# A change to a kernel

A Trainium2 kernel in Tile for eight cores. Each change is traced through the code before it is run; then its result is given, and at the end why.

## The inputs

From the reference program:

~~~python
D_MODEL = 1024
BATCH = 1
SEQ = 256
DEPTH = 2
MEM_LEN = 256
EPS = 1e-6
D_FF = 2816
CONV_WIDTH = 3
CONV_CH = D_MODEL // 2
SWA_HEADS = 8
SWA_KV_HEADS = 2
SWA_HEAD_DIM = 64
WINDOW = 128
MOBA_HEADS = 8
MOBA_KV_HEADS = 4
MOBA_HEAD_DIM = D_MODEL // MOBA_HEADS
MOBA_BLOCK = 256
MOBA_TOPK = 3
MOBA_Q_CHUNK = 16
REL_BUCKETS = 32
REL_MAX_DIST = 128
REL_HEADS = SWA_HEADS
XA_HEADS = 4
XA_HEAD_DIM = 128
XA_W = XA_HEADS * XA_HEAD_DIM
N_EVEN = (DEPTH + 1) // 2
N_ODD = DEPTH // 2
SWA_Q_W = SWA_HEADS * SWA_HEAD_DIM
SWA_KV_W = SWA_KV_HEADS * SWA_HEAD_DIM
EVEN_IN = 3 * CONV_CH + SWA_Q_W + 2 * SWA_KV_W
EVEN_MIX = CONV_CH + SWA_Q_W
MOBA_Q_W = MOBA_HEADS * MOBA_HEAD_DIM
MOBA_KV_W = MOBA_KV_HEADS * MOBA_HEAD_DIM
ODD_IN = MOBA_Q_W + 2 * MOBA_KV_W
kernel_name = 'hybrid_shortconv_swa_moba_macaron'
_drawn_inputs = setup_float32
def setup_float32(seed: int = 0) -> dict:
    key = jax.random.key(0)
    ks = jax.random.split(key, 32)
    f32 = jnp.float32
    def w(k, shape, fan_in):
        return jax.random.normal(k, shape, f32) * fan_in ** -0.5
    def gain(k, shape):
        return 1.0 + 0.02 * jax.random.normal(k, shape, f32)
    return {
        'x': jax.random.normal(ks[0], (BATCH, SEQ, D_MODEL), f32),
        'mem': jax.random.normal(ks[1], (BATCH, MEM_LEN, D_MODEL), f32),
        'ffn1_norm': gain(ks[2], (DEPTH, D_MODEL)),
        'ffn1_w_gate': w(ks[3], (DEPTH, D_MODEL, D_FF), D_MODEL),
        'ffn1_w_up': w(ks[4], (DEPTH, D_MODEL, D_FF), D_MODEL),
        'ffn1_w_down': w(ks[5], (DEPTH, D_FF, D_MODEL), D_FF),
        'mix_norm': gain(ks[6], (DEPTH, D_MODEL)),
        'ev_w_in': w(ks[7], (N_EVEN, D_MODEL, EVEN_IN), D_MODEL),
        'ev_conv_w': w(ks[8], (N_EVEN, CONV_WIDTH, CONV_CH), CONV_WIDTH),
        'ev_sinks': 0.5 * jax.random.normal(ks[9], (N_EVEN, SWA_HEADS), f32),
        'ev_w_out': w(ks[10], (N_EVEN, EVEN_MIX, D_MODEL), EVEN_MIX),
        'od_w_in': w(ks[11], (N_ODD, D_MODEL, ODD_IN), D_MODEL),
        'od_w_out': w(ks[12], (N_ODD, MOBA_Q_W, D_MODEL), MOBA_Q_W),
        'rel_bias': 0.2 * jax.random.normal(ks[13], (REL_BUCKETS, REL_HEADS), f32),
        'xa_norm': gain(ks[14], (DEPTH, D_MODEL)),
        'xa_w_q': w(ks[15], (DEPTH, D_MODEL, XA_W), D_MODEL),
        'xa_w_kv': w(ks[16], (DEPTH, D_MODEL, 2 * XA_W), D_MODEL),
        'xa_w_o': w(ks[17], (DEPTH, XA_W, D_MODEL), XA_W),
        'mem_norm': gain(ks[18], (D_MODEL,)),
        'ffn2_norm': gain(ks[19], (DEPTH, D_MODEL)),
        'ffn2_w_gate': w(ks[20], (DEPTH, D_MODEL, D_FF), D_MODEL),
        'ffn2_w_up': w(ks[21], (DEPTH, D_MODEL, D_FF), D_MODEL),
        'ffn2_w_down': w(ks[22], (DEPTH, D_FF, D_MODEL), D_FF),
        'final_norm': gain(ks[23], (D_MODEL,)),
    }
def setup_float32(seed=0):
    import zlib
    import numpy as np
    out = dict(_drawn_inputs(seed))
    spreads = {}
    factors = {'ffn1_norm': 4.157,
     'ev_sinks': 5.402,
     'xa_norm': 8.0,
     'mem_norm': 8.0,
     'ffn2_norm': 6.158,
     'final_norm': 2.901}
    for name, (base, spread) in spreads.items():
        noise = np.random.default_rng([zlib.crc32(name.encode()), seed]).standard_normal(out[name].shape)
        drawn = base * np.exp(spread * noise) if base else spread * noise
        out[name] = __import__('jax').numpy.asarray(drawn.astype(out[name].dtype))
    for name, factor in factors.items():
        out[name] = (out[name] * factor).astype(out[name].dtype)
    return out
def setup_inputs():
    return {k: jnp.asarray(v).astype(jnp.bfloat16) for k, v in setup_float32(0).items()}
~~~

## The kernel

This version passes the check below.

~~~python
import math
import ml_dtypes
import numpy as np
import concourse.bass as bass
from concourse import mybir
DT = mybir.dt.bfloat16
F32 = mybir.dt.float32
HF = mybir.dt.float16
ALU = mybir.AluOpType
ACTF = mybir.ActivationFunctionType
BF = ml_dtypes.bfloat16
ORDER = ""
LOG = []
FILL = 1.0
EIGHT = ("core_a", "core_b", "hbm")
GROUPS = [list(range(8))]
D, FF, KD, TOK, NG = 1024, 352, 8, 16, 2
FC = ((0, 128), (128, 128), (256, 96))
EPS = 1e-6
NEG = -1e30
def input_shard_spec():
    return {
        "ffn1_w_gate": (None, None, EIGHT),
        "ffn1_w_up": (None, None, EIGHT),
        "ffn1_w_down": (None, EIGHT, None),
        "ffn2_w_gate": (None, None, EIGHT),
        "ffn2_w_up": (None, None, EIGHT),
        "ffn2_w_down": (None, EIGHT, None),
        "ev_conv_w": (None, None, EIGHT),
        "ev_sinks": (None, EIGHT),
        "rel_bias": (None, EIGHT),
        "xa_w_kv": (None, None, EIGHT),
        "od_w_out": (None, EIGHT, None),
    }
def _rel_bucket(n):
    n = max(n, 0)
    if n < 16:
        return n
    big = 16 + int(np.float32(np.log(np.float32(n) / np.float32(16))) / np.float32(math.log(8.0)) * np.float32(16))
    return min(big, 31)
def _consts():
    ident = np.eye(128, dtype=np.float32)
    onehot = np.zeros((32, 384), np.float32)
    for col in range(384):
        onehot[_rel_bucket(255 - col), col] = 1.0
    dist = np.arange(128)[:, None] + 128 - np.arange(256)[None, :]
    swa = np.where((dist >= 0) & (dist < 128), 0.0, NEG).astype(np.float32)
    causal = np.where(dist >= 0, 0.0, NEG).astype(np.float32)
    masks = np.concatenate([swa, causal], axis=1).astype(BF)
    return ident.astype(BF), masks, onehot.astype(BF)
def kernel(tc, ins, outs):
    nc = tc.nc
    out = outs[0]
    PE, V, A, P, SP = nc.tensor, nc.vector, nc.scalar, nc.gpsimd, nc.sync
    pid = nc.sync.partition_id()
    ident_np, masks_np, onehot_np = _consts()
    ident_d = nc.inline_tensor(ident_np, name="ident_consts")
    masks_d = nc.inline_tensor(masks_np, name="mask_consts")
    onehot_d = nc.inline_tensor(onehot_np, name="onehot_consts")
    A.preload_act_table_set("natural_log_exp_and_others")
    from contextlib import ExitStack
    ctx = ExitStack()
    wp = ctx.enter_context(tc.sbuf_pool(name="weights", bufs=1))
    cp = ctx.enter_context(tc.sbuf_pool(name="consts", bufs=1))
    wk = ctx.enter_context(tc.sbuf_pool(name="work", bufs=1))
    ps_g = ctx.enter_context(tc.psum_pool(name="ps_g", bufs=1))
    ps_dn = ctx.enter_context(tc.psum_pool(name="ps_dn", bufs=1))
    def bank(which, g, shape, dtype=F32):
        return ps_g.tile(shape, dtype, name=f"b{which}{g}", tag=f"b{which}{g}")
    def work(g, name, shape, dtype=F32):
        return wk.tile(shape, dtype, name=name, tag=f"{name}{g}")
    identt = cp.tile([128, 128], DT, name="identt")
    ident = identt[:]
    masks = cp.tile([128, 512], DT, name="masks")
    mask_s, mask_c = masks[:, 0:256], masks[:, 256:512]
    dram = ctx.enter_context(tc.tile_pool(name="dram", bufs=1, space=bass.MemoryType.DRAM))
    bias_d = dram.tile([128, 384], DT, name="bias_d")
    onehot = cp.tile([32, 384], DT, name="onehot")
    table = cp.tile([32, 1], DT, name="table")
    ones = cp.tile([128, 128], DT, name="ones")
    xmin = cp.tile([64, D], DT, name="xmin")
    xin, min_ = xmin[0:32, :], xmin[32:64, :]
    gstage = cp.tile([83, 128], DT, name="gstage")
    gains = cp.tile([128, 83], F32, name="gains")
    sink_bf = cp.tile([128, 1], DT, name="sink_bf")
    sink = cp.tile([128, 1], F32, name="sink")
    nsink = cp.tile([128, 1], F32, name="nsink")
    xres = [cp.tile([128, KD, TOK], F32, name=f"xres{g}") for g in range(NG)]
    bias_s = cp.tile([128, 256], F32, name="bias_s")
    bias_c = cp.tile([128, 256], F32, name="bias_c")
    wg, wu, wd = {}, {}, {}
    for f in range(4):
        wg[f] = wp.tile([128, KD, FF], DT, name=f"wg{f}", tag=f"wg{f % 2}")
        wu[f] = wp.tile([128, KD, FF], DT, name=f"wu{f}", tag=f"wu{f % 2}")
        wd[f] = wp.tile([128, 3, D], DT, name=f"wd{f}", tag=f"wd{f % 2}")
    ev_in = wp.tile([128, KD, 384], DT, name="ev_in")
    od_in = wp.tile([128, KD, 384], DT, name="od_in")
    w_out = [wp.tile([128, D], DT, name=f"w_out{l}") for l in range(2)]
    xq = [wp.tile([128, KD, 512], DT, name=f"xq{l}", tag="xq") for l in range(2)]
    xo = [wp.tile([128, 4, D], DT, name=f"xo{l}", tag="xo") for l in range(2)]
    wkv = [wp.tile([128, KD, 128], DT, name=f"wkv{l}", tag="wkv") for l in range(2)]
    cb = ctx.enter_context(tc.sbuf_pool(name="coll", bufs=1))
    ag_all = [cb.tile([128, 8, 2, KD, TOK], HF, name=f"ag{g}") for g in range(NG)]
    ag = [t[:, 0:4].rearrange("p a j k t -> p (a j) k t") for t in ag_all]
    fin = [t[:, 4:8].rearrange("p a j k t -> p (a j k t)").bitcast(DT) for t in ag_all]
    rcv_f = [cb.tile([128, D], F32, name=f"rcvf{g}") for g in range(NG)]
    mem_ag = cb.tile([128, 8, 2, KD, 32], HF, name="mem_ag")
    kv_ag = [cb.tile([128, 8, 2 - l, 256], HF, name=f"kv_ag{l}") for l in range(2)]
    vx = [cb.tile([128, 2, 4, 128], HF, name=f"vx{l}") for l in range(2)]
    def kp(ap):
        return ap.rearrange("(k p) c -> p k c", p=128)
    def load_gu(f):
        n = "ffn1" if f % 2 == 0 else "ffn2"
        l = f // 2
        r = []
        for t, s in ((wg[f], ins[n + "_w_gate"]), (wu[f], ins[n + "_w_up"])):
            for h in range(2):
                r.append(lambda t=t, s=s, h=h: SP.dma_start(
                    out=t[:, 4 * h:4 * h + 4, :], in_=kp(s[l, 512 * h:512 * h + 512, :])))
        return [(0.36, d) for d in (r[0], r[2], r[1], r[3])]
    def load_d(f):
        n = "ffn1" if f % 2 == 0 else "ffn2"
        s = ins[n + "_w_down"]
        l = f // 2
        return [
            (0.52, lambda: SP.dma_start(out=wd[f][:, 0:2, :], in_=kp(s[l, 0:256, :]))),
            (0.2, lambda: SP.dma_start(out=wd[f][0:96, 2, :], in_=s[l, 256:352, :])),
        ]
    def dyn(dst, lo, src, start, width):
        return width / 512, lambda: SP.dma_start(out=dst[:, :, lo:lo + width], in_=kp(src[0, :, bass.ds(start, width)]))
    kv4 = (pid // 4) * 64
    kv2 = (pid // 2) * 128
    evw, odw = ins["ev_w_in"], ins["od_w_in"]
    load_ev = [dyn(ev_in, 64 * j, evw, pid * 64 + 512 * j, 64) for j in (2, 3)]
    load_ev += [dyn(ev_in, 256 + 64 * j, evw, kv4 + 2048 + 128 * j, 64) for j in range(2)]
    load_ev += [dyn(ev_in, 64 * j, evw, pid * 64 + 512 * j, 64) for j in (0, 1)]
    load_od = [dyn(od_in, 0, odw, pid * 128, 128)]
    load_od += [dyn(od_in, 128 + 128 * j, odw, kv2 + 1024 + 512 * j, 128) for j in range(2)]
    evo, odo = ins["ev_w_out"], ins["od_w_out"]
    load_evo = [
        (0.13, lambda q=q: SP.dma_start(out=w_out[0][64 * q:64 * q + 64, :], in_=evo[0, bass.ds(pid * 64 + 512 * q, 64), :]))
        for q in range(2)
    ]
    load_odo = [(0.26, lambda: SP.dma_start(out=w_out[1][:], in_=odo[0]))]
    def rows(dst, src, n):
        return [
            (n * src.shape[1] / 4096, lambda k=k: SP.dma_start(out=dst[:, k:k + n, :], in_=kp(src[128 * k:128 * k + 128 * n, :])))
            for k in range(0, src.shape[0] // 128, n)
        ]
    def load_xq(l):
        return rows(xq[l], ins["xa_w_q"][l], 4)
    def load_xo(l):
        return rows(xo[l], ins["xa_w_o"][l], 2)
    def load_kv(l):
        return rows(wkv[l], ins["xa_w_kv"][l], 8)
    queue = load_d(0) + [(0.13, lambda: SP.dma_start(out=masks[:], in_=masks_d[:, :]))] + load_kv(0) + load_ev + load_evo + load_xq(0) + load_xo(0)
    queue += load_gu(1) + load_d(1)
    queue += load_kv(1) + load_gu(2) + load_d(2) + load_od + load_odo + load_xq(1) + load_xo(1)
    queue += load_gu(3) + load_d(3)
    def after(d, first):
        tc.add_manual_dep(
            d.ins, first.ins.name,
            mybir.DependencyInfo(mybir.DependencyClass.Sync, mybir.DependencyReason.DATA),
            reason="pace weight loads")
    def issue(first, mb=0.75):
        while queue and mb > 0:
            size, start = queue.pop(0)
            after(start(), first)
            mb -= size
    V.memset(gstage[64:83, :], 0.0)
    for g in range(NG):
        SP.dma_start(out=xin[g * TOK:(g + 1) * TOK, :], in_=ins["x"][0, bass.ds(pid * TOK + g * 128, TOK), :])
    SP.dma_start(out=min_, in_=ins["mem"][0, bass.ds(pid * 32, 32), :])
    A.dma_start(out=identt[:], in_=ident_d[:, :])
    A.dma_start(out=gstage[0:16, :], in_=ins["ffn1_norm"][:, :].rearrange("l (k p) -> (l k) p", p=128))
    A.dma_start(out=gstage[64:72, :], in_=ins["mem_norm"][:].rearrange("(k p) -> k p", p=128))
    A.dma_start(out=gstage[16:32, :], in_=ins["mix_norm"][:, :].rearrange("l (k p) -> (l k) p", p=128))
    A.dma_start(out=gstage[32:48, :], in_=ins["xa_norm"][:, :].rearrange("l (k p) -> (l k) p", p=128))
    for h in range(2):
        for t, s in ((wg[0], ins["ffn1_w_gate"]), (wu[0], ins["ffn1_w_up"])):
            (SP.dma_start(out=t[:, 4 * h:4 * h + 4, :], in_=kp(s[0, 512 * h:512 * h + 512, :])))
    P.dma_start(out=gstage[48:64, :], in_=ins["ffn2_norm"][:, :].rearrange("l (k p) -> (l k) p", p=128))
    P.dma_start(out=gstage[72:80, :], in_=ins["final_norm"][:].rearrange("(k p) -> k p", p=128))
    P.dma_start(out=gstage[80:83, 0:64], in_=ins["ev_conv_w"][0])
    P.dma_start(out=table[:], in_=ins["rel_bias"][:, :])
    P.dma_start(out=onehot[:], in_=onehot_d[:, :])
    P.dma_start(out=sink_bf[:], in_=ins["ev_sinks"][0:1, 0:1].partition_broadcast(128))
    V.memset(ones[:], 1.0 / D)
    ident_h = cp.tile([128, 128], HF, name="ident_h")
    V.tensor_copy(out=ident_h[:], in_=ident)
    epst = cp.tile([128, 1], F32, name="epst")
    V.memset(epst[:], EPS)
    half = cp.tile([128, 128], HF, name="half")
    V.tensor_scalar(out=half[:], in0=ident, scalar1=0.5, scalar2=None, op0=ALU.mult)
    def gain(col):
        return gains[:, col * 8:col * 8 + 8]
    G_F1, G_MIX, G_XA, G_F2, G_MEM, G_FIN = (0, 1), (2, 3), (4, 5), (6, 7), 8, 9
    def split(src, dst, lo):
        V.tensor_copy(out=dst, in_=src)
        return V.tensor_tensor(out=lo, in0=src, in1=dst, op=ALU.subtract)
    def rmsnorm(g, gcol, dst, lo=None):
        x = xres[g]
        sq = work(g, "sq", [128, KD, TOK], DT)
        A.activation(sq[:], x[:], ACTF.Square)
        pss = bank("z", g, [128, TOK])
        for k in range(KD):
            PE.matmul(pss[:], ones[:], sq[:, k, :], start=(k == 0), stop=(k == KD - 1))
        xg = work(g, "xg", [128, KD, TOK])
        V.tensor_tensor(out=xg[:], in0=x[:], in1=gain(gcol).unsqueeze(2).to_broadcast([128, KD, TOK]), op=ALU.mult)
        yield 0.2, 1.0
        rstd = work(g, "rstd", [128, TOK])
        A.activation(rstd[:], pss[:], ACTF.Ln, bias=epst[:])
        A.activation(rstd[:], rstd[:], ACTF.Exp, scale=-0.5)
        rb = rstd[:].unsqueeze(1).to_broadcast([128, KD, TOK])
        if lo is None:
            return V.tensor_tensor(out=dst, in0=xg[:], in1=rb, op=ALU.mult)
        V.tensor_tensor(out=xg[:], in0=xg[:], in1=rb, op=ALU.mult)
        return split(xg[:], dst, lo)
    n_coll = NG * 13 + 3
    shared = [t[:] for t in (*ag_all, *rcv_f, mem_ag, *kv_ag)] + ag + fin
    shared += [t[:].rearrange("p (r f) -> p r f", r=8) for t in rcv_f]
    shared += [t[:, 0:512].bitcast(HF).rearrange("p (r f) -> p r f", r=8) for t in rcv_f]
    cc = ctx.enter_context(tc.collective(replica_groups=GROUPS, shared_outs=shared, sems=n_coll))
    sems = iter(cc.sems)
    n_sent = [0]
    def allgather(dst, src, pattern):
        s = next(sems)
        n_sent[0] += 1
        inc = cc.remote_dma_broadcast_einops(dst, src, remote_sem=s, repeat=pattern)
        cc.wait_inc(s, inc, acquire=[dst])
    def alltoall(dst, src, pattern, **sizes):
        s = next(sems)
        n_sent[0] += 1
        inc = cc.remote_dma_broadcast_einops(dst, src, remote_sem=s, rearrange=pattern, sizes=sizes or None)
        cc.wait_inc(s, inc, acquire=[dst])
    def gather_norm(g, gcol, mid=()):
        xn = work(g, "xn", [128, KD, TOK], HF)
        done = yield from rmsnorm(g, gcol, xn[:])
        allgather(ag[g], xn[:], "R p k t -> S p R k t")
        issue(done)
        yield 0.0, 2.8
        yield from mid
    lock = [None]
    def reduce_out(g, groups, weight, fine=False, mid=()):
        while lock[0] is not None:
            yield None
        lock[0] = g
        pd = ps_dn.tile([128, 2, 4, 128], F32, name="pd", tag="pd")
        part = work(g, "partf" if fine else "part", [128, 8, KD, TOK], F32 if fine else HF)
        n_groups = len(groups)
        for gi, terms in enumerate(groups):
            last = gi == n_groups - 1
            if gi:
                yield 0.9, 0.9
            for k in range(KD):
                for ti, (lhs, rhs) in enumerate(terms):
                    PE.matmul(pd[:, k // 4, k % 4, :], lhs(k), rhs,
                              start=(k % 4 == 0 and gi == 0 and ti == 0),
                              stop=(k % 4 == 3 and last and ti == len(terms) - 1))
                if last and k % 4 == 3:
                    n = k // 4
                    o = part[:, :, 4 * n:4 * n + 4, :].rearrange("p s k t -> p k s t")
                    i = pd[:, n].rearrange("p k (s t) -> p k s t", t=TOK)
                    done = V.tensor_copy(out=o, in_=i) if n else A.activation(o, i, ACTF.Copy)
        lock[0] = None
        rc = rcv_f[g][:] if fine else rcv_f[g][:, 0:512].bitcast(HF)
        rc = rc.rearrange("p (r f) -> p r f", r=8)
        alltoall(rc, part[:].rearrange("p s k t -> p s (k t)"), "R p S f -> S p R f")
        issue(done)
        yield 0.45, 3.0
        yield from mid
        if fine:
            sm = work(g, "sg", [128, KD * TOK])
            V.tensor_reduce(out=sm[:], in_=rc.rearrange("p r f -> p f r"), axis=mybir.AxisListType.X, op=ALU.add)
            xv = xres[g][:].rearrange("p k t -> p (k t)")
            V.scalar_tensor_tensor(out=xv, in0=sm[:], scalar=0.5, in1=xv, op0=ALU.mult, op1=ALU.add)
        else:
            pr = bank("z", g, [128, KD, TOK])
            for r in range(8):
                PE.matmul(pr[:], weight, rc[:, r, :], start=(r == 0), stop=(r == 7))
            V.tensor_tensor(out=xres[g][:], in0=xres[g][:], in1=pr[:], op=ALU.add)
        yield 0.45, 0.9
    def ffn(f, g, mid=()):
        fine = f == 0
        acts = [ag_all[g][:, :, j] for j in range(2)] if fine else [ag[g]]
        na = len(acts)
        h = work(g, "h", [128, 3, 128], HF)
        hl = work(g, "hl", [128, 3, 128], HF) if fine else None
        gc = work(g, "gc", [128, 3, 128])
        sg = work(g, "sg", [128, 3, 128])
        def proj(which, w, cl, ch):
            ps = bank(which, g, [128, ch - cl, 128])
            for c in range(cl, ch):
                lo, cs = FC[c]
                for ai, act in enumerate(acts):
                    for k in range(KD):
                        PE.matmul(ps[0:cs, c - cl, :], w[:, k, lo:lo + cs], act[:, :, k, :],
                                  start=(k == 0 and ai == 0), stop=(k == KD - 1 and ai == na - 1))
            return ps
        def gate(pg, sl):
            V.tensor_scalar(out=gc[sl], in0=pg[sl[0]], scalar1=-40.0, scalar2=None, op0=ALU.max)
            A.activation(sg[sl], gc[sl], ACTF.Exp, scale=-1.0)
            A.activation(sg[sl], sg[sl], ACTF.Ln, bias=1.0)
            A.activation(sg[sl], sg[sl], ACTF.Exp, scale=-1.0)
        def up(pu, sl):
            V.tensor_tensor(out=gc[sl], in0=gc[sl], in1=pu[sl[0]], op=ALU.mult)
        def hidden(sl):
            if fine:
                V.tensor_tensor(out=sg[sl], in0=gc[sl], in1=sg[sl], op=ALU.mult)
                split(sg[sl], h[sl], hl[sl])
            else:
                V.tensor_tensor(out=h[sl], in0=gc[sl], in1=sg[sl], op=ALU.mult)
        s0, s1 = (slice(0, 128), slice(0, 2)), (slice(0, 96), slice(2, 3))
        gate(proj("x", wg[f], 0, 2), s0)
        yield 0.9 * na, 0.9 * na, 1
        up(proj("y", wu[f], 0, 2), s0)
        yield 0.9 * na, 0.9 * na, 1
        gate(proj("x", wg[f], 2, 3), s1)
        yield 0.45 * na, 0.45 * na, 1
        hidden(s0)
        up(proj("y", wu[f], 2, 3), s1)
        yield 0.45 * na, 0.9 * na
        hidden(s1)
        def terms(c):
            cs = FC[c][1]
            return [(lambda k: wd[f][0:cs, c, 128 * k:128 * k + 128], hh[0:cs, c, :]) for hh in [h, hl][:na]]
        yield from reduce_out(g, [terms(0) + terms(1), terms(2)], half[:], fine, mid)
    kt = [cp.tile([128, 256], HF, name=f"kt{l}") for l in range(2)]
    vt = [cp.tile([128, 2, 128], HF, name=f"vt{l}") for l in range(2)]
    vcv = cp.tile([64, 2 + 256], HF, name="vcv")
    V.memset(vcv[:, 0:2], 0.0)
    nl_t = [cp.tile([128, 257], F32, name=f"nl{g}") for g in range(NG)]
    zeros = cp.tile([128, 256], DT, name="zeros")
    V.memset(zeros[:], 0.0)
    cdiag = cp.tile([64, 3, 64], HF, name="cdiag")
    def softmax_pv(l, g, qT, ktile, vtile, lo, bias, scale, sunk, y, banks):
        dh = 128 - lo
        nk = g + 1
        c0 = 256 - 128 * nk
        nl = nl_t[g]
        pl = bank(banks[0], g, [128, 256])
        PE.matmul(pl[:, c0:256], qT[lo:128, :], ktile[lo:128, 0:128 * nk], start=True, stop=True)
        nm = work(g, "nm", [128, 1])
        V.tensor_tensor_reduce(
            out=nl[:, c0:256], in0=pl[:, c0:256], in1=bias[:, c0:256], scale=-scale,
            scalar=nsink[:] if sunk else 1e30, op0=ALU.add, op1=ALU.min, accum_out=nm[:])
        p = work(g, "p", [128, 257], HF)
        den = work(g, "den", [128, 1])
        c1 = 257 if sunk else 256
        A.activation(p[:, c0:c1], nl[:, c0:c1], ACTF.Exp, bias=nm[:], scale=-1.0, accum_out=den[:])
        yield 0.2, 0.8
        r = work(g, "r", [128, 1])
        V.reciprocal(r[:], den[:])
        dg = work(g, "dg", [128, 128], HF)
        V.tensor_scalar(out=dg[:], in0=ident, scalar1=r[:], scalar2=None, op0=ALU.mult)
        yield 0.0, 0.8
        pt_ps = bank(banks[1], g, [128, 2, 128])
        for j in range(nk):
            PE.matmul(pt_ps[:, j, :], p[:, c0 + 128 * j:c0 + 128 * j + 128], dg[:], start=True, stop=True)
        pt = work(g, "pt", [128, 2, 128], HF)
        A.activation(pt[:, 0:nk, :], pt_ps[:, 0:nk, :], ACTF.Copy)
        yield 0.1, 0.7
        po = bank(banks[2], g, [128, 128])
        for j in range(nk):
            PE.matmul(po[lo:128, :], vtile[:, j, 0:dh], pt[:, j, :], start=(j == 0), stop=(j == nk - 1))
        return A.activation(y[lo:128, :], po[lo:128, :], ACTF.Copy)
    def transpose_v(l, g, vs, lo, which):
        pt = bank(which, g, [128, 128], HF)
        PE.transpose(pt[:, 0:128 - lo], vs[lo:128, :], ident_h[lo:128, lo:128])
        V.tensor_copy(out=vt[l][:, g, 0:128 - lo], in_=pt[:, 0:128 - lo])
    def even_mix(g):
        act = ag[g]
        qT = work(g, "qT", [128, 128], HF)
        y = work(g, "y", [128, 128], HF)
        vs = work(g, "vs", [128, 128], HF)
        cb_ = work(g, "cb", [64, 2, 128])
        def proj(which, lo):
            ps = bank(which, g, [128, 128])
            for k in range(KD):
                PE.matmul(ps[:], ev_in[:, k, lo:lo + 128], act[:, :, k, :], start=(k == 0), stop=(k == KD - 1))
            return ps
        pu = proj("x", 128)
        A.activation(qT[64:128, :], pu[64:128, :], ACTF.Copy)
        pk = proj("y", 256)
        V.tensor_copy(out=kt[0][64:128, 128 * g:128 * g + 128], in_=pk[0:64, :])
        A.activation(vs[64:128, :], pk[64:128, :], ACTF.Copy)
        yield 0.9, 0.9
        pb = proj("z", 0)
        sm = softmax_pv(0, g, qT, kt[0], vt[0], 64, bias_s, 0.125, True, y, "yyz")
        A.activation(cb_[:, 0, :], pb[64:128, :], ACTF.Copy)
        step = next(sm)
        A.activation(cb_[:, 1, :], pb[0:64, :], ACTF.Copy)
        yield 0.65, 1.3
        c0 = 2 + 128 * g
        V.tensor_tensor(out=vcv[:, c0:c0 + 128], in0=pu[0:64, :], in1=cb_[:, 0, :], op=ALU.mult)
        transpose_v(0, g, vs, 64, "z")
        yield next(sm)
        pc = bank("x", g, [64, 128])
        for j in range(3):
            PE.matmul(pc[:], cdiag[:, j, :], vcv[:, c0 - 2 + j:c0 + 126 + j], start=(j == 0), stop=(j == 2))
        yield next(sm)
        V.tensor_tensor(out=y[0:64, :], in0=pc[:], in1=cb_[:, 1, :], op=ALU.mult)
        done = yield from sm
        return y, done
    def odd_mix(g):
        act = ag[g]
        qT = work(g, "qT", [128, 128], HF)
        y = work(g, "y", [128, 128], HF)
        vs = work(g, "vs", [128, 128], HF)
        def proj(which, j):
            ps = bank(which, g, [128, 128])
            for k in range(KD):
                PE.matmul(ps[:], od_in[:, k, 128 * j:128 * j + 128], act[:, :, k, :], start=(k == 0), stop=(k == KD - 1))
            return ps
        A.activation(qT[:], proj("x", 0)[:], ACTF.Copy)
        V.tensor_copy(out=kt[1][:, 128 * g:128 * g + 128], in_=proj("y", 1)[:])
        yield 0.9, 0.9
        A.activation(vs[:], proj("z", 2)[:], ACTF.Copy)
        sm = softmax_pv(1, g, qT, kt[1], vt[1], 0, bias_c, 128 ** -0.5, False, y, "xzy")
        yield next(sm)
        transpose_v(1, g, vs, 0, "y")
        done = yield from sm
        return y, done
    def mixer(l, g):
        y, done = yield from (even_mix(g) if l == 0 else odd_mix(g))
        yield 0.1, 0.4
        yield from reduce_out(g, [[(lambda k: w_out[l][:, 128 * k:128 * k + 128], y[:])]], ident_h[:])
    qx = [cp.tile([128, 2, 4, 32], HF, name=f"qx{g}") for g in range(NG)]
    for g in range(NG):
        V.memset(qx[g][:], 0.0)
    def xattn(l, g):
        fine = l == 0
        xn = work(g, "xnx", [128, 2, KD, TOK], HF)
        yield from rmsnorm(g, G_XA[l], xn[:, 0], xn[:, 1] if fine else None)
        yield 0.0, 1.4 if fine else 0.9
        pq = bank("x", g, [128, 4, TOK])
        na = 2 if fine else 1
        for h in range(4):
            for ai in range(na):
                for k in range(KD):
                    PE.matmul(pq[:, h, :], xq[l][:, k, 128 * h:128 * h + 128], xn[:, ai, k, :],
                              start=(k == 0 and ai == 0), stop=(k == KD - 1 and ai == na - 1))
        V.tensor_copy(out=qx[g][:, 0, :, 0:TOK], in_=pq[:])
        terms = [(0, 0)]
        if fine:
            V.tensor_tensor(out=qx[g][:, 1, :, 0:TOK], in0=pq[:], in1=qx[g][:, 0, :, 0:TOK], op=ALU.subtract)
            terms = [(0, 0), (0, 1), (1, 0)]
        yield 0.8 * na, 0.8 * na + 0.4
        pl = bank("y", g, [128, 256])
        for ti, (qi, ki) in enumerate(terms):
            for h in range(4):
                PE.matmul(pl[32 * h:32 * h + 32, :], qx[g][:, qi, h, :], kv_ag[l][:, h, ki, :],
                          start=(ti == 0), stop=(ti == len(terms) - 1))
        sc = 128 ** -0.5
        nm = work(g, "nm", [128, 1])
        V.tensor_tensor_reduce(out=nl_t[g][:, 0:256], in0=pl[:], in1=zeros[:], scale=-sc, scalar=1e30,
                               op0=ALU.add, op1=ALU.min, accum_out=nm[:])
        p = work(g, "p", [128, 257], HF)
        den = work(g, "den", [128, 1])
        A.activation(p[:, 0:256], nl_t[g][:, 0:256], ACTF.Exp, bias=nm[:], scale=-1.0, accum_out=den[:])
        r = work(g, "r", [128, 1])
        V.reciprocal(r[:], den[:])
        dg = work(g, "dg", [128, 128], HF)
        V.tensor_scalar(out=dg[:], in0=ident, scalar1=r[:], scalar2=None, op0=ALU.mult)
        yield 0.3, 2.2
        pt_ps = bank("z", g, [128, 2, 4, 32])
        for j in range(2):
            PE.matmul(pt_ps[:, j, :, :], p[:, 128 * j:128 * j + 128], dg[:], start=True, stop=True)
        pt = work(g, "ptx", [128, 2, 4, TOK], HF)
        A.activation(pt[:], pt_ps[:, :, :, 0:TOK], ACTF.Copy)
        yield 0.1, 0.6
        po = bank("x", g, [128, 4, TOK])
        for h in range(4):
            for j in range(2):
                PE.matmul(po[:, h, :], vx[l][:, j, h, :], pt[:, j, h, :], start=(j == 0), stop=(j == 1))
        ox = work(g, "ox", [128, 4, TOK], HF)
        V.tensor_copy(out=ox[:], in_=po[:])
        yield 0.2, 0.6
        pr = bank("y", g, [128, KD, TOK])
        for k in range(KD):
            for h in range(4):
                PE.matmul(pr[:, k, :], xo[l][:, h, 128 * k:128 * k + 128], ox[:, h, :], start=(h == 0), stop=(h == 3))
        V.tensor_tensor(out=xres[g][:], in0=xres[g][:], in1=pr[:], op=ALU.add)
        yield 0.8, 1.3
    def finish(g):
        xn = work(g, "xn", [128, KD, TOK], HF)
        yield from rmsnorm(g, G_FIN, xn[:])
        yield 0.0, 0.9
        pt = bank("x", g, [TOK, KD, 128], HF)
        for k in range(KD):
            PE.transpose(pt[:, k, :], xn[:, k, :], ident_h[:])
        o = work(g, "o", [TOK, KD, 128], DT)
        A.activation(o[:, 0:4], pt[:, 0:4], ACTF.Copy)
        V.tensor_copy(out=o[:, 4:8], in_=pt[:, 4:8])
        allgather(fin[g], o[:].rearrange("t k p -> t (k p)"), "R t f -> S (R t) f")
        SP.dma_start(out=out[0, 128 * g:128 * g + 128, :], in_=fin[g])
        yield 0.3, 1.0
    def fill(us):
        if lock[0] is None:
            warm = ps_dn.tile([128, 2, 512], F32, name="pd", tag="pd")
            for _ in range(int(us / 0.11)):
                PE.matmul(warm[:, 0, 0:256], ones[:], zeros[:], start=True, stop=True)
    ET = mybir.EngineType
    order = ctx.enter_context(tc.manual_schedule(engines={ET.PE, ET.DVE, ET.Activation, ET.Pool}))
    stat = cp.tile([64, 2], F32, name="stat")
    dgf = cp.tile([64, 32], F32, name="dgf")
    dgh = cp.tile([64, 2, 32], DT, name="dgh")
    xn0 = cp.tile([128, NG, 2, KD, TOK], HF, name="xn0")
    memn = cp.tile([128, 2, KD, 32], HF, name="memn")
    def stats(r):
        sqx = work(0, "partf", [128, 8, KD, TOK])[r].rearrange("p s k t -> p (s k t)")
        A.activation(sqx, xmin[r, :], ACTF.Square, accum_out=stat[r, 0:1])
        A.activation(stat[r, 1:2], stat[r, 0:1], ACTF.Ln, bias=epst[r, :], scale=1.0 / D)
        A.activation(stat[r, 1:2], stat[r, 1:2], ACTF.Exp, scale=-0.5)
        V.tensor_scalar(out=dgf[r, :], in0=ident[r, r], scalar1=stat[r, 1:2], scalar2=None, op0=ALU.mult)
        split(dgf[r, :], dgh[r, 0, :], dgh[r, 1, :])
    def normed(r, g):
        pn = bank("x", g, [128, KD, 32])
        for k in range(KD):
            for j in range(2):
                PE.matmul(pn[:, k, :], xmin[r, 128 * k:128 * k + 128], dgh[r, j, :], start=(j == 0), stop=(j == 1))
        return pn
    def scaled(pn, gcol, lo, n, dst, dst_lo):
        xg = work(0 if lo else 1, "xg" if n == TOK else "xg32_", [128, KD, n])
        V.tensor_tensor(out=xg[:], in0=pn[:, :, lo:lo + n], in1=gain(gcol).unsqueeze(2).to_broadcast([128, KD, n]), op=ALU.mult)
        return split(xg[:], dst, dst_lo)
    rx, rm = slice(0, 32), slice(32, 64)
    fill(3.0)
    stats(rx)
    pgt = bank("y", 0, [128, 83], DT)
    PE.transpose(pgt[:], gstage[:], ident[0:83, 0:83])
    V.tensor_copy(out=gains[:], in_=pgt[:])
    ptx = bank("y", 1, [128, KD, 32], DT)
    for k in range(KD):
        PE.transpose(ptx[:, k, :], xin[:, 128 * k:128 * k + 128], ident[0:32, 0:32])
    pn = normed(rx, 0)
    for g in range(NG):
        done = scaled(pn, G_F1[0], g * TOK, TOK, xn0[:, g, 0], xn0[:, g, 1])
        allgather(ag_all[g][:], xn0[:, g], "R p j k t -> S p R j k t")
    issue(done)
    stats(rm)
    fill(1.0)
    pn = normed(rm, 1)
    for g in range(NG):
        V.tensor_copy(out=xres[g][:], in_=ptx[:, :, g * TOK:(g + 1) * TOK])
    done = scaled(pn, G_MEM, 0, 32, memn[:, 0], memn[:, 1])
    allgather(mem_ag[:], memn[:], "R p a k t -> S p R a k t")
    issue(done)
    def bias_tables():
        V.tensor_copy(out=sink[:], in_=sink_bf[:])
        V.tensor_scalar(out=nsink[:], in0=sink_bf[:], scalar1=-1.0, scalar2=None, op0=ALU.mult)
        for g in range(NG):
            V.tensor_copy(out=nl_t[g][:, 256:257], in_=nsink[:])
        for j in range(3):
            V.tensor_scalar(out=cdiag[:, j, :], in0=ident[0:64, 0:64], scalar1=gains[0:64, 80 + j:81 + j], scalar2=None, op0=ALU.mult)
        tb = cp.tile([32, 128], DT, name="tb")
        V.tensor_copy(out=tb[:], in_=table[:].to_broadcast([32, 128]))
        pb = bank("z", 1, [128, 384])
        PE.matmul(pb[:], tb[:], onehot[:], start=True, stop=True)
        bt = cp.tile([128, 384], DT, name="bt")
        A.activation(bt[:], pb[:], ACTF.Copy)
        A.dma_start(out=bias_d[:], in_=bt[:])
    bsk = cp.tile([128, 256], DT, name="bsk")
    def bias_load():
        skew = bias_d[:].rearrange("p c -> (p c)")[127:127 + 128 * 383].rearrange("(p c) -> p c", c=383)[:, 0:256]
        SP.dma_start(out=bsk[:], in_=skew)
    def bias_finish():
        V.scalar_tensor_tensor(out=bias_s[:], in0=bsk[:], scalar=8.0, in1=mask_s, op0=ALU.mult, op1=ALU.add)
        V.scalar_tensor_tensor(out=bias_c[:], in0=bsk[:], scalar=128 ** 0.5, in1=mask_c, op0=ALU.mult, op1=ALU.add)
    def mem_kv(l):
        na = 2 - l
        while lock[0] is not None:
            yield None
        pk = ps_dn.tile([128, 2, 256], F32, name="pd", tag="pd")[:, 0]
        for ai in range(na):
            for k in range(KD):
                PE.matmul(pk, wkv[l][:, k, :], mem_ag[:, :, ai, k, :],
                          start=(k == 0 and ai == 0), stop=(k == KD - 1 and ai == na - 1))
        kvs = wk.tile([128, na, 256], HF, name="kvs", tag=f"kvs{l}")
        done = A.activation(kvs[:, 0, :], pk, ACTF.Copy)
        if na == 2:
            done = V.tensor_tensor(out=kvs[:, 1, :], in0=pk, in1=kvs[:, 0, :], op=ALU.subtract)
        allgather(kv_ag[l][:], kvs[:], "R p a m -> S p R a m")
        issue(done)
        yield 0.9 * na, 0.9 * na + 3.5
    def mem_v(l):
        while lock[0] is not None:
            yield None
        pt = ps_dn.tile([128, 2, 1024], HF, name="pd", tag="pd")
        for j in range(2):
            pj = pt[:, j, 0:512].rearrange("p (h d) -> p h d", h=4)
            for h in range(4):
                PE.transpose(pj[:, h, :], kv_ag[l][:, 4 + h, 0, 128 * j:128 * j + 128], ident_h[:])
            V.tensor_copy(out=vx[l][:, j], in_=pj)
        yield 0.4, 1.0
    def mem_start():
        bias_finish()
        yield from mem_kv(0)
    def group(g):
        mid = [mem_start(), mem_v(0), mem_kv(1), mem_v(1)] if g == 1 else [()] * 4
        for l in range(2):
            yield from ffn(2 * l, g, mid[0] if l == 0 else ())
            yield from gather_norm(g, G_MIX[l], mid[1] if l == 0 else ())
            yield from mixer(l, g)
            yield from xattn(l, g)
            yield from gather_norm(g, G_F2[l])
            yield from ffn(2 * l + 1, g, mid[2] if l == 0 else ())
            if l == 0:
                yield from gather_norm(g, G_F1[1], mid[3])
        yield from finish(g)
    bias_tables()
    bias_load()
    fill(1.5)
    runs = {"a": group(0), "b": group(1)}
    ready = {"a": 0.0, "b": 5.5}
    pe_free, who = 0.0, "a"
    order = iter(ORDER)
    while runs:
        who = next(order, None) or min(runs, key=lambda n: (ready[n], n))
        if who not in runs:
            continue
        before = ready[who]
        first, c0 = nc.next_id(), n_sent[0]
        try:
            step = next(runs[who])
        except StopIteration:
            del runs[who]
            continue
        if step is None:
            ready[who] = max(before, pe_free) + 0.3
            continue
        busy, latency = step[:2]
        LOG.append((who, first, nc.next_id(), c0, n_sent[0], len(step) > 2))
        t = max(before, pe_free) if busy else before
        if busy:
            pe_free = t + busy
        ready[who] = t + latency
    issue(done, 1000.0)
    ctx.close()
~~~

## The check

Each version is built for the chip and then run in the instruction-level simulator with its race detector on. The run must end, and the outputs must be finite and agree with the reference within bounds. A version can fail by a data race, a semaphore race, a deadlock, NaN or inf, wrong values, a read of memory that it has not written, or a refusal by the build. The simulator fills memory that was never written with NaN and refuses most reads of bytes that still belong to an earlier tile. Tile gives a tile its slot at its first write; tiles of one tag take their slots in the order in which the code first writes them, while other ready work may be reordered; a deadlock over slots is found when the kernel is built.

## Change 1, to the kernel above

~~~diff
--- before.py
+++ after.py
@@ -11,7 +11,8 @@
 BF = ml_dtypes.bfloat16
 ORDER = ""
 LOG = []
-FILL = 1.0
+FILL = 0.0
+MB = 0.45
 EIGHT = ("core_a", "core_b", "hbm")
 GROUPS = [list(range(8))]
 D, FF, KD, TOK, NG = 1024, 352, 8, 16, 2
@@ -162,7 +163,7 @@
             d.ins, first.ins.name,
             mybir.DependencyInfo(mybir.DependencyClass.Sync, mybir.DependencyReason.DATA),
             reason="pace weight loads")
-    def issue(first, mb=0.75):
+    def issue(first, mb=MB):
         while queue and mb > 0:
             size, start = queue.pop(0)
             after(start(), first)
@@ -207,7 +208,7 @@
             PE.matmul(pss[:], ones[:], sq[:, k, :], start=(k == 0), stop=(k == KD - 1))
         xg = work(g, "xg", [128, KD, TOK])
         V.tensor_tensor(out=xg[:], in0=x[:], in1=gain(gcol).unsqueeze(2).to_broadcast([128, KD, TOK]), op=ALU.mult)
-        yield 0.2, 1.0
+        yield 0.4, 0.8
         rstd = work(g, "rstd", [128, TOK])
         A.activation(rstd[:], pss[:], ACTF.Ln, bias=epst[:])
         A.activation(rstd[:], rstd[:], ACTF.Exp, scale=-0.5)
@@ -238,7 +239,7 @@
         done = yield from rmsnorm(g, gcol, xn[:])
         allgather(ag[g], xn[:], "R p k t -> S p R k t")
         issue(done)
-        yield 0.0, 2.8
+        yield 0.0, 2.4, "x"
         yield from mid
     lock = [None]
     def reduce_out(g, groups, weight, fine=False, mid=()):
@@ -267,7 +268,7 @@
         rc = rc.rearrange("p (r f) -> p r f", r=8)
         alltoall(rc, part[:].rearrange("p s k t -> p s (k t)"), "R p S f -> S p R f")
         issue(done)
-        yield 0.45, 3.0
+        yield 0.45, 2.7, "z"
         yield from mid
         if fine:
             sm = work(g, "sg", [128, KD * TOK])
@@ -353,7 +354,7 @@
         V.reciprocal(r[:], den[:])
         dg = work(g, "dg", [128, 128], HF)
         V.tensor_scalar(out=dg[:], in0=ident, scalar1=r[:], scalar2=None, op0=ALU.mult)
-        yield 0.0, 0.8
+        yield 0.0, 0.8, banks[1]
         pt_ps = bank(banks[1], g, [128, 2, 128])
         for j in range(nk):
             PE.matmul(pt_ps[:, j, :], p[:, c0 + 128 * j:c0 + 128 * j + 128], dg[:], start=True, stop=True)
@@ -462,7 +463,7 @@
         V.reciprocal(r[:], den[:])
         dg = work(g, "dg", [128, 128], HF)
         V.tensor_scalar(out=dg[:], in0=ident, scalar1=r[:], scalar2=None, op0=ALU.mult)
-        yield 0.3, 2.2
+        yield 0.3, 1.8, "z"
         pt_ps = bank("z", g, [128, 2, 4, 32])
         for j in range(2):
             PE.matmul(pt_ps[:, j, :, :], p[:, 128 * j:128 * j + 128], dg[:], start=True, stop=True)
@@ -495,11 +496,11 @@
         allgather(fin[g], o[:].rearrange("t k p -> t (k p)"), "R t f -> S (R t) f")
         SP.dma_start(out=out[0, 128 * g:128 * g + 128, :], in_=fin[g])
         yield 0.3, 1.0
-    def fill(us):
-        if lock[0] is None:
-            warm = ps_dn.tile([128, 2, 512], F32, name="pd", tag="pd")
+    def fill(us, which="x", g=0):
+        if us >= 0.11:
+            warm = bank(which, g, [128, 256])
             for _ in range(int(us / 0.11)):
-                PE.matmul(warm[:, 0, 0:256], ones[:], zeros[:], start=True, stop=True)
+                PE.matmul(warm[:], ones[:], zeros[:], start=True, stop=True)
     ET = mybir.EngineType
     order = ctx.enter_context(tc.manual_schedule(engines={ET.PE, ET.DVE, ET.Activation, ET.Pool}))
     stat = cp.tile([64, 2], F32, name="stat")
@@ -615,11 +616,14 @@
     ready = {"a": 0.0, "b": 5.5}
     pe_free, who = 0.0, "a"
     order = iter(ORDER)
+    wait_bank = {"a": None, "b": None}
     while runs:
         who = next(order, None) or min(runs, key=lambda n: (ready[n], n))
         if who not in runs:
             continue
         before = ready[who]
+        if wait_bank[who] and before - pe_free > 0.3:
+            fill(FILL * (before - pe_free), wait_bank[who], "ab".index(who))
         first, c0 = nc.next_id(), n_sent[0]
         try:
             step = next(runs[who])
@@ -630,7 +634,8 @@
             ready[who] = max(before, pe_free) + 0.3
             continue
         busy, latency = step[:2]
-        LOG.append((who, first, nc.next_id(), c0, n_sent[0], len(step) > 2))
+        wait_bank[who] = step[2] if len(step) > 2 and isinstance(step[2], str) else None
+        LOG.append((who, first, nc.next_id(), c0, n_sent[0], len(step) > 2 and step[2] == 1, before, max(before, pe_free) + latency, latency))
         t = max(before, pe_free) if busy else before
         if busy:
             pe_free = t + busy
~~~

### Trace

1. The hunks in order.
 - Constants: `FILL = 0.0`, `MB = 0.45`.
 - `issue(first, mb=MB)`: the budget for weight loads per call falls from 0.75 to 0.45.
 - Yields in `rmsnorm`, `gather_norm`, `reduce_out`, `softmax_pv` and `xattn`: new costs, and some carry a bank letter.
 - `fill`: writes `bank(which, g, [128, 256])` (tags bx0 and so on) instead of `pd`.
 - Driver loop: `wait_bank`, a conditional `fill`, a longer LOG tuple.

2. Does the in-loop `fill` write a live bank? `fill(FILL * (...), ...)` passes 0.0, and `if us >= 0.11` skips the body. No tile is made there.

3. The three fixed fills now take tag bx0.
 - `fill(3.0)` precedes `normed(rx, 0)`, which takes bx0 next. Its 27 matmuls read `ones` and `zeros`, both memset earlier in the code.
 - `fill(1.0)` comes after both `scaled(pn, ...)` calls on the first `pn`, so that tile has its last reader before the new tile's first write. `ptx` sits in by1 and the second `pn` in bx1.
 - `fill(1.5)` precedes group a's first `proj("x", ...)`.
 - [128, 256] fp32 is 1 KiB, within one bank. The next user, `normed`, starts each column group with `start=(j == 0)`, which clears the bits. These lines close the fills.

4. Bank letters in yields: `isinstance(step[2], str)` separates them from the `1` that `ffn` yields, and step 2 keeps them without effect on banks. What the yields do change is which group runs next, and so the order in which code is emitted.

5. Question: does `issue` still emit every weight load before the code that reads it? The loop `while queue and mb > 0` pops only until 0.45 is spent. The queue sizes are: d0 .52, .2; masks .13; kv0 .25; ev six of .125; evo two of .13; xq0 two of .5; xo0 two of .5; gu1 four of .36; d1 .52, .2; kv1 .25; and so on. Calls pop as follows.
 - Call 1: d0 first part. Call 2: d0 second part, masks, kv0. Call 3: four ev. Call 4: two ev, both evo.
 - Calls 5 and 6: xq0. Calls 7 and 8: xo0.
 - Calls 9 and 10: gu1, two each. Call 11: `wd[1][:, 0:2, :]`. Call 12: `wd[1][0:96, 2, :]` and kv1 (.45 − .2 − .25 = 0 stops it).
 With 0.75, call 7 already finished d1.

6. Calls 1 and 2 are the `issue(done)` lines before the loop, so `wd[0]`, masks and kv0 are emitted in time. The rest depends on the driver, run by hand with a at 0.0 and b at 5.5.
 - a runs ffn(0) at 0, 1.8, 3.6, 4.5; b starts at 5.5; a enters `reduce_out` at 6.3 and emits call 3 at 8.2.
 - b emits call 4 at 14.05. a's `gather_norm` emits call 5 at 14.85.
 - b's `mem_kv(0)` emits call 6 at 17.15. a's even_mix starts at 17.25, with all ev entries and evo emitted by call 4.
 - a's mixer `reduce_out` emits call 7 at 23.3; b's `gather_norm` emits call 8 at 24.55.

7. a's xattn reads `xq[0]` when resumed at 29.1 and `xo[0]` at 34.45. Calls 5 to 8 precede both, so these loads are in time.

8. Next, ffn(1) of group a.
 - b's mixer `reduce_out` emits call 9 at 34.0 (half of gu1). a's `gather_norm(g, G_F2[0])` emits call 10 at 36.6 (the other half).
 - a resumes ffn(1) at 39.0 and its `proj` calls read `wg[1]` and `wu[1]`, written by calls 9 and 10. Just in time.
 - b meanwhile is in xattn: norm at 37.65, then 38.45, pq at 39.85, softmax at 41.9, with ready 44.2. No `issue` call stands in xattn.
 - a's steps at 39.9, 42.4 and 43.15 lead to ready 44.05, ahead of b.

9. At 44.05 a enters `reduce_out` for f=1. `lock[0]` is None, so it proceeds at once and emits `PE.matmul(pd[...], lhs(k), rhs, ...)` with `lhs` = `wd[f][0:cs, c, 128 * k:128 * k + 128]`, f=1, c=0 and 1. Only ten `issue` calls have run. The first write of `wd[1]` is in call 11, and this group's own `issue(done)` stands after these matmuls. So the matmuls are emitted with no earlier write of `wd[1]`. Does the tag give old bytes? `wd[1]` has tag wd1, whose other user `wd[3]` is later still, so nothing has written that slot.

10. Could hand-timing errors rescue it? Before a's last down matmuls, a has made four calls in the loop (ffn0, norm, mixer, norm), plus two at the start. b can add ffn0, `mem_kv(0)`, norm, mixer and the second norm: five. That makes at most eleven, and `wd[1][0:96, 2, :]`, read by `terms(2)`, needs call 12. The twelfth could come only from b's own ffn(1) `reduce_out`, and b trails a by 5.5 plus its memory work. `ORDER = ""` gives no override. So the finding does not rest on small time differences.

11. What follows from the early read? In the code's order the matmul reads a tile with no producer, so no dependency on a load exists. The later DMA would be ordered after the read. So nothing moves the load ahead. Tile gives the slot at the first write, and there is none yet. How this is worded is not in the printed lines; in substance it is a read of unwritten memory. If the slot had to wait for a write that itself follows the read, it could show as a deadlock instead.

12. Remaining places: the LOG tuple is only appended to, and the collective count `NG * 13 + 3` is untouched, since no allgather or alltoall was added or removed.

13. Weighing: the fills and bank letters close. The smaller budget starves `wd[1]` before group a's second FFN down projection, on every schedule this driver makes. The forecast is a failure by reading memory never written, with a deadlock at build as the less likely form.

Verdict before the run: it reads memory that it has not written, or goes out of bounds (chance of passing: 4 in 100).

### Result

The version read memory that it had not written, or went out of bounds.

~~~text
concourse.bass_interp.WorkerFailure: Worker process crashed during simulation: 1 (exit code 1), 2 (exit code 1), 3 (exit code 1), 4 (exit code 1), 5 (exit code 1), 6 (exit code 1), 7 (exit code 1), 8 (exit code 1)
Worker 1 raised RuntimeError: Attempt to read data for sbuf tensor wd1_135 (id: 26) accessed memory that's uninitialized
(The other workers' errors are in this exception's `raised`, and on stderr.)
~~~

## Trying a fix

Step 9 found this: `wd1_135` is the tile `wd[1]`, read by the down projection of group a's ffn(1) after ten `issue` calls, while its first load stands in call 11. `MB = 0.45` set it off. A repair can tie each weight's emission to its first reader, at any pace.

~~~diff
--- before.py
+++ after.py
@@ -164,6 +164,6 @@
             mybir.DependencyInfo(mybir.DependencyClass.Sync, mybir.DependencyReason.DATA),
             reason="pace weight loads")
-    def issue(first, mb=MB):
-        while queue and mb > 0:
+    def issue(first, mb=MB, left=99):
+        while queue and (mb > 0 or len(queue) > left):
             size, start = queue.pop(0)
             after(start(), first)
@@ -239,5 +239,5 @@
         done = yield from rmsnorm(g, gcol, xn[:])
         allgather(ag[g], xn[:], "R p k t -> S p R k t")
-        issue(done)
+        issue(done, left={2: 31, 6: 20, 1: 14, 3: 10, 7: 0}[gcol])
         yield 0.0, 2.4, "x"
         yield from mid
@@ -433,5 +433,6 @@
         fine = l == 0
         xn = work(g, "xnx", [128, 2, KD, TOK], HF)
-        yield from rmsnorm(g, G_XA[l], xn[:, 0], xn[:, 1] if fine else None)
+        done = yield from rmsnorm(g, G_XA[l], xn[:, 0], xn[:, 1] if fine else None)
+        issue(done, 0.0, (27, 6)[l])
         yield 0.0, 1.4 if fine else 0.9
         pq = bank("x", g, [128, 4, TOK])
~~~

The queue holds 43 loads. The limits leave 31, 27, 20, 14, 10, 6 and 0 of them before the even mixer, xattn(0), ffn(1) with `wkv[1]`, ffn(2), the odd mixer, xattn(1) and ffn(3), whichever group comes first. The 0.45 pace stays elsewhere. Loads emitted sooner may wait for a shared slot, but its old readers should already be emitted. The remaining risk is a second fault from the changed order of the groups. Chance of passing: 88 in 100.

The patched version passed the check.

The run confirms that the limits cure the fault (not run on a chip): both parts of `wd[1]` are traced by the first group's `gather_norm(g, G_F2[0])` at the latest. They give up the pace of 0.45 where a limit binds, in a burst. The figures 31 to 0 were not tested one by one, and they hold only for these 43 entries. `wd[0]`, `masks` and `wkv[0]` still rest on the two `issue(done)` calls before the loop.

## Why change 1 failed

The rule comes from the code: a tile's load must be traced before its reader, because only then does the reader depend on that load. In the kernel before the change a budget of 0.75 finishes `load_d(1)` by call 7, which the two calls before the loop, a's four and b's first supply. On a chip the matmul would multiply by whatever bytes that SBUF slot held, since no load precedes it in the program; the code settles that harm (not run).

The trace in hindsight. The forecast was right. Steps 5 to 9 decided it, and their pops agree with the code. Step 10's ceiling, 2 + 4 + 5 = 11 calls, also holds, so the finding did not rest on the hand times. Step 11 left open whether the build would find a deadlock instead; the result settles that, since the build succeeded and the simulator stopped at the uninitialized read. The patched version keeps `MB = 0.45`, the costs and the new `fill`, and passes.

To carry over. When a change shrinks the budget of a queue that emits loads as a side effect of other calls, count the calls made before each weight's first reader and check that its load is traced by then.
